# A change to a kernel

A Trainium2 kernel in raw Bass. Each change is traced through the code before it is run; then its result is given, and at the end why.

## The inputs

From the reference program:

~~~python
D_MODEL = 1024
BATCH = 1
SEQ = 512
DEPTH = 2
DEC_BATCH = 1
DEC_SEQ = 256
PAST_LEN = 128
N_MIXERS = 2
N_A = (DEPTH + 1) // 2
N_B = DEPTH // 2
CHUNK = 64
EPS = 1e-6
MLSTM_HEADS = 4
MLSTM_QK = D_MODEL // 2
MLSTM_V = D_MODEL
MLSTM_DK = MLSTM_QK // MLSTM_HEADS
MLSTM_DV = MLSTM_V // MLSTM_HEADS
MLSTM_IN = 2 * MLSTM_QK + 2 * MLSTM_V + 4 * MLSTM_HEADS
M_INIT = -1e30
GLA_HEADS = 4
GLA_K = D_MODEL // 2
GLA_V = D_MODEL
GLA_DK = GLA_K // GLA_HEADS
GLA_DV = GLA_V // GLA_HEADS
GLA_RANK = 16
GLA_TAU = 16.0
GLA_IN = 2 * GLA_K + 2 * GLA_V + 2 * GLA_RANK
D_FF = ((8 * D_MODEL // 3 + 255) // 256) * 256
kernel_name = "bidir_mlstm_gla_hybrid_encoder"
_drawn_inputs = setup_inputs
def setup_inputs(seed: int = 0) -> dict:
    key = jax.random.key(seed)
    ks = jax.random.split(key, 20)
    f32 = jnp.float32
    nrm = lambda k, s, sc: jax.random.normal(k, s, f32) * sc
    gate_offset = jnp.repeat(jnp.array([0.0, 3.0, 0.0, 3.0], f32), MLSTM_HEADS)
    return {
        "x_prompt": nrm(ks[0], (BATCH, SEQ, D_MODEL), 1.0),
        "x_sample": nrm(ks[1], (DEC_BATCH, DEC_SEQ, D_MODEL), 1.0),
        "norm_mix_g": 1.0 + nrm(ks[2], (DEPTH, D_MODEL), 0.02),
        "norm_ffn_g": 1.0 + nrm(ks[3], (DEPTH, D_MODEL), 0.02),
        "norm_final_g": 1.0 + nrm(ks[4], (D_MODEL,), 0.02),
        "mlstm_w_in": nrm(ks[5], (N_A, D_MODEL, MLSTM_IN), D_MODEL ** -0.5),
        "mlstm_b_gate": gate_offset + nrm(ks[6], (N_A, 4 * MLSTM_HEADS), 0.1),
        "mlstm_head_g": 1.0 + nrm(ks[7], (N_A, MLSTM_V), 0.02),
        "mlstm_w_out": nrm(ks[8], (N_A, MLSTM_V, D_MODEL), MLSTM_V ** -0.5),
        "gla_w_in": nrm(ks[9], (N_B, D_MODEL, GLA_IN), D_MODEL ** -0.5),
        "gla_w_a2": nrm(ks[10], (N_B, 2, GLA_RANK, GLA_K), GLA_RANK ** -0.5),
        "gla_b_a": nrm(ks[11], (N_B, 2, GLA_K), 0.1),
        "gla_head_g": 1.0 + nrm(ks[12], (N_B, GLA_V), 0.02),
        "gla_w_out": nrm(ks[13], (N_B, GLA_V, D_MODEL), GLA_V ** -0.5),
        "ffn_w_gu": nrm(ks[14], (DEPTH, D_MODEL, 2 * D_FF), D_MODEL ** -0.5),
        "ffn_w_down": nrm(ks[15], (DEPTH, D_FF, D_MODEL), D_FF ** -0.5),
    }
def setup_inputs(seed=0):
    import zlib
    import numpy as np
    out = dict(_drawn_inputs(seed))
    spreads = {}
    factors = {'norm_ffn_g': 2.774,
     'norm_final_g': 2.872,
     'mlstm_head_g': 3.997,
     'gla_b_a': 2.954,
     'gla_head_g': 6.312}
    for name, (base, spread) in spreads.items():
        noise = np.random.default_rng([zlib.crc32(name.encode()), seed]).standard_normal(out[name].shape)
        drawn = base * np.exp(spread * noise) if base else spread * noise
        out[name] = __import__('jax').numpy.asarray(drawn.astype(out[name].dtype))
    for name, factor in factors.items():
        out[name] = (out[name] * factor).astype(out[name].dtype)
    return out
~~~

## The kernel

This version passes the check below. Parts that the changes do not touch are left out, as marked.

~~~python
from contextlib import ExitStack
import concourse.bass as bass
from concourse import mybir
F32 = mybir.dt.float32
F32R = mybir.dt.float32r
ALU = mybir.AluOpType
ACT = mybir.ActivationFunctionType
P = 128
SEQS = (512, 256)
T = sum(SEQS)
HT = T // 2
TT = T // P
D = 1024
KC = D // P
NH = 4
DK = 128
DV = 256
QK = NH * DK
DFF = 2816
W = 256
EPS = 1e-6
M_INIT = -1e30
GLA_TAU = 16.0
RANK = 16
PIVOT = P // 2 - 1
BLOCKS = (8, 8, 6)
PAIRS = 25
# ... lines 28 to 34 stand in the diff
LAST_T = (3, 3, 3, 3, 5, 5)
OUTS = [(0, 0), (0, 1), (0, 2), (0, 3), (1, 3), (1, 2), (1, 1), (1, 0), (0, 4), (0, 5), (1, 5), (1, 4)]
TURN_AT, SCORES_AT = (4, 6), 7
OUT_BANKS = [6 + i % 2 for i in range(12 * NH)]
GATE_BANK = 4
MAXIMA_AT = (1, 4, 8)
MAXIMA_BANKS = [(7, 6, 5)] + [(5, 5, 5)] * (NH - 1)
# ... lines 42 to 46 left out
KEY_BANK = (7, 3)
# ... lines 48 to 61 left out
def build(nc, x_prompt, x_sample, norm_mix_g, norm_ffn_g, norm_final_g,
# ... lines 63 to 65 left out
    w_in = [w[0].rearrange("(k p) n -> p k n", p=P) for w in (mlstm_w_in, gla_w_in)]
# ... lines 67 to 69 left out
    with ExitStack() as ctx:
        def sb(name, shape, dt=F32, to=ctx):
            return to.enter_context(nc.sbuf_tensor(name, shape, dt))
        def sem(name):
            return ctx.enter_context(nc.semaphore(name))
# ... lines 75 to 80 left out
        xT = sb("xT", [P, KC, T])
# ... lines 82 to 91 left out
        raw, w_hi, w_lo = zip(slot_0, slot_1)
        decay, hs_m = (decay_0, decay_1), (hs_m0, hs_m1)
        x_keep = nc.dram_tensor("x_keep", [P, KC, T], F32).ap()
        ht = sb("ht", [P, 4, HT])
# ... lines 96 to 100 left out
        rstd = sb("rstd", [P, 2, HT])
        sq_sum = sb("sq_sum", [P, 2, HT])
# ... lines 103 to 107 left out
        ones = sb("ones", [P, P])
        ident = sb("ident", [P, P])
        with ExitStack() as r:
            vec_rows = sb("vec_rows", [64, P], F32, r)
            cols = sb("cols", [P, TT, 100], F32, r)
            gate_raw = sb("gate_raw", [P, KC, 2 * RANK], F32, r)
        w_a2 = sb("w_a2", [96, 2, QK], F32R)
        vec = sb("vec", [P, 64])
        gate_bias = sb("gate_bias", [P, 1])
# ... lines 117 to 119 left out
        eps_col = sb("eps_col", [P, 1])
        x_sq = sb("x_sq", [P, TT])
        rms = sb("rms", [P, 2, TT])
# ... lines 123 to 125 left out
        h_hi = sb("h_hi", [P, KC, T], F32R)
        h_lo = sb("h_lo", [P, KC, T], F32R)
        state = sb("state", [P, 2, DV])
        hs_g = [sb("hs_g0", [P, TT, DV]), hs_g1]
# ... lines 130 to 132 left out
        HV = 2 * T + TT * (DV + 1)
        HR = -(-HV // 4) * 4
        with ExitStack() as r:
            xs = sb("xs", [P, TT, D], F32, r)
# ... lines 137 to 142 left out
        with ExitStack() as r:
            g_hi = sb("g_hi", [P, KC, P], F32R, r)
            g_lo = sb("g_lo", [P, KC, P], F32R, r)
            with ExitStack() as r2:
                g_pre = sb("g_pre", [100, T], F32, r2)
                g_soft = sb("g_soft", [100, T], F32, r2)
                g_log = sb("g_log", [64, T], F32, r2)
                g_cum = sb("g_cum", [64, T], F32, r2)
                g_cols = sb("g_cols", [P, T], F32, r2)
            with ExitStack() as r2:
                sg = sb("sg", [P, 4, HT], F32, r2)
                at = sb("at", [P, 4, HT], F32, r2)
                w_a2_raw = sb("w_a2_raw", [96, 2, QK], F32, r2)
        o_gate = sb("o_gate", [P, KC, T])
        bank = [ctx.enter_context(nc.psum_tensor(f"bank{i}", [P, 512], F32)) for i in range(8)]
        q_of = [qkv[:, h, 0:T] for h in range(NH)]
        k_of = [qkv[:, h, T:2 * T] for h in range(NH)]
        v_all = qkv[:, :, 2 * T:HV].rearrange("p h (t n) -> p h t n", t=TT)
        y_hi = [y_parts[:, c // 2, (c % 2) * T:(c % 2 + 1) * T] for c in range(KC)]
        y_lo = [y_parts[:, c // 2, (2 + c % 2) * T:(3 + c % 2) * T] for c in range(KC)]
# ... lines 163 to 169 stand in the diff
        y_stored = sem("y_stored")
        x_kept = sem("x_kept")
        x_back = [sem(f"x_back{i}") for i in range(4)]
        consts = sem("consts")
        vec_t, vec_ready = sem("vec_t"), sem("vec_ready")
# ... lines 175 to 181 stand in the diff
        ht_ready, hi_ready, lo_ready = sem("ht_ready"), sem("hi_ready"), sem("lo_ready")
        gw_zero, gw_hi, gw_lo = sem("gw_zero"), sem("gw_hi"), sem("gw_lo")
        gate_mm, gate_rows = sem("gate_mm"), sem("gate_rows")
        gate_act, gate_dve = sem("gate_act"), sem("gate_dve")
        cols_t, cols_ready = sem("cols_t"), sem("cols_ready")
        v_ones = sem("v_ones")
        a_hi_done, a_ready = sem("a_hi_done"), sem("a_ready")
        st_ready, cm_ready, exp_done, mask_done, p_ready = (
            sem("st_ready"), sem("cm_ready"), sem("exp_done"), sem("mask_done"), sem("p_ready"))
        pv_ready, den_step, fin_done = sem("pv_ready"), sem("den_step"), sem("fin_done")
# ... lines 192 to 197 left out
        a_mm, a_taken, a_masked, a_summed = sem("a_mm"), sem("a_taken"), sem("a_masked"), sem("a_summed")
        a2_zero, a2_split, rows_hi = sem("a2_zero"), sem("a2_split"), sem("rows_hi")
        kt_ready, kt_taken, u_ready, first_state, state_step = (
            sem("kt_ready"), sem("kt_taken"), sem("u_ready"), sem("first_state"), sem("state_step"))
        o_mm = sem("o_mm")
        gate_done = sem("gate_done")
        fin_scaled, last_sq, tok_sum, rms_done, rms_inv, fin_t = (
            sem("fin_scaled"), sem("last_sq"), sem("tok_sum"), sem("rms_done"), sem("rms_inv"), sem("fin_t"))
        fin_copied = [sem(f"fin_copied{i}") for i in range(2)]
        halves = [slice(0, HT), slice(HT, T)]
# ... lines 208 to 233 stand in the diff
                sp.dma_start(gate_bias[at_p:at_p + 4, :],
                             mlstm_b_gate[0, c:c + 4].rearrange("(p a) -> p a", a=1)).then_inc(bias_loaded, 16)
            def keep_x(L):
                sp.wait_ge(ht_ready, NORM_S[2 * L] + 16)
                sp.dma_start(x_keep[:, :, :], xT[:, :, :]).then_inc(x_kept, 16)
            def bring_x(n):
                sp.dma_start(xT[:, 2 * n:2 * n + 2, :], x_keep[:, 2 * n:2 * n + 2, :]).then_inc(x_back[n], 16)
            def load_gate(L, h):
                n = 2 * (PAIRS * L + PO) + h
                sp.wait_ge(w_lo_ready, n if h else n - 1)
# ... lines 244 to 302 left out
        def _(pe):
            def mm(out, lhsT, rhs, start, stop):
                return nc.tensor.matmul(out, lhsT, rhs, start=start, stop=stop)
            def side_by_side(groups, parts, half, kdim, before=None, k_from=0, k_end=True):
                r_hi, r_lo = parts
                lasts = []
                for k in range(k_from, kdim):
                    if before is not None:
                        before(k)
                    r0, r1 = r_hi(k)[:, halves[half]], r_lo(k)[:, halves[half]]
                    end = k == kdim - 1 and k_end
                    for out, wh, wl in groups:
                        mm(out, wh(k), r0, k == 0, False)
                        mm(out, wh(k), r1, False, False)
                        last = mm(out, wl(k), r0, False, end)
                        if end:
                            lasts.append(last)
                return lasts
            h_of = (lambda k: h_hi[:, k, :]), (lambda k: h_lo[:, k, :])
            y_of = (lambda k: y_hi[k]), (lambda k: y_lo[k])
            a_of = (lambda k: a_hi[:, k, :]), (lambda k: a_lo[:, k, :])
            def tile_begin(q, s):
                pe.wait_ge(w_lo_ready, 2 * q + s + 1)
                pe.wait_ge(taken[s], 4 * q)
            def of_tile(s, g):
                cs = slice(g % 2 * P, (g % 2 + 1) * P)
                return bank[4 * s + g][:, 0:HT], lambda k: w_hi[s][:, k, cs], lambda k: w_lo[s][:, k, cs]
            def tile_group(s, g, parts, kdim, before=None):
                last, = side_by_side([of_tile(s, g)], parts, g // 2, kdim, before)
                last.then_inc(mm_done[s], 1)
            def tile_seq(q, s, parts, kdim, before=(None,) * 4, hook=None):
                hook = hook or {}
                tile_begin(q, s)
                for g in range(4):
                    tile_group(s, g, parts, kdim, before[g])
# ... lines 338 to 347 stand in the diff
                    pe.wait_ge(lo_ready, NORM_S[e] + 8 * half + k + 1)
                return before
# ... lines 350 to 374 stand in the diff
                return before
            def first_out(L, g, k0, k1):
                for last in side_by_side([of_tile(0, g)], y_of, g // 2, k1, y_before(L, g // 2), k0, k1 == KC):
                    last.then_inc(mm_done[0], 1)
            def gate_filler(q0):
                at = [0]
                def fill(n):
                    for _ in range(n):
                        unit, step = divmod(at[0], 3 * KC)
                        h, g = divmod(unit, 4)
                        k, part = divmod(step, 3)
                        if step == 0:
# ... lines 387 to 390 left out
                            else:
                                before = unit - 1
                                pe.wait_ge(taken[before // 4 % 2], 4 * (q0 + PO + before // 8) + before % 4 + 1)
                        cs = slice(g % 2 * P, (g % 2 + 1) * P)
# ... lines 395 to 486 left out
            def gla(q0):
# ... lines 488 to 604 left out
                pe.wait_ge(taken[1], 4 * (q0 + POUT))
                pe.wait_ge(a_taken, 3 * NH)
                return lambda g: turn(NH - 1, g, 4 + g)
# ... lines 608 to 643 stand in the diff
                    pe.wait_ge(a2_split, 2)
                    pe.wait_ge(taken[0], 4 * (q0 + PK) + 4)
                    logit(0, 0, 0, 3)
                    pe.wait_ge(taken[1], 4 * (q0 + PK) + 4)
                    logit(0, 0, 1, 7)
                for i in range(2):
                    for s in range(2):
                        tile_begin(i + q0 + PVAL, s)
                        for t in range(TT):
                            out = bank[4 * s + t // 2][:, (t % 2) * W:(t % 2 + 1) * W]
                            ts = slice(t * P, (t + 1) * P)
                            for k in range(KC):
                                mm(out, h_hi[:, k, ts], w_hi[s][:, k, :], k == 0, False)
                                mm(out, h_lo[:, k, ts], w_hi[s][:, k, :], False, False)
                                last = mm(out, h_hi[:, k, ts], w_lo[s][:, k, :], False, k == KC - 1)
# ... lines 659 to 718 left out
                        def before(k):
                            pe.wait_ge(a_ready, f0 + 4 * (k // 2) + 2 * half + k % 2 + 1)
# ... lines 721 to 736 left out
            for half in range(2):
# ... lines 738 to 747 left out
                for t in range(3 * half, 3 * half + 3):
                    for hf in range(2):
# ... lines 750 to 755 left out
                        for c in range(4):
                            last = nc.tensor.transpose(bank[1 + n % 4][:, c * P:(c + 1) * P],
# ... lines 758 to 760 left out
        def _(act):
            def split(q, s, wait=True):
                act.wait_ge(raw_loaded[s], 16 * (q + 1))
                if wait:
                    act.wait_ge(mm_done[s], 4 * q)
                nc.scalar.copy(w_hi[s][:, :, :], raw[s][:, :, :]).then_inc(w_hi_ready, 1)
            def split_gate(L, h):
                n = PAIRS * L + PO
                act.wait_ge(raw_loaded[h % 2], 16 * (n + h // 2 + 1))
                act.wait_ge(mm_done[(h + 1) % 2 if h else 0], 4 * (n + (h + 1) // 2))
                nc.scalar.copy(w_hi[0][:, :, :], raw[0][:, :, :]).then_inc(w_hi_ready, 1)
            def take_gate(L, u):
                h, g = divmod(u, 4)
# ... lines 774 to 780 stand in the diff
            def high(s, out):
                act.wait_ge(ht_ready, s + 1)
                nc.scalar.copy(out, ht[:, s % 4, :]).then_inc(hi_ready, 1)
            def log_exp_table():
                nc.scalar.preload_act_table_set("natural_log_exp_and_others")
            def norm_rstd(e, half):
                act.wait_ge(ss_done, 2 * e + half + 1)
                nc.scalar.activation(rstd[:, half, :], bank[3 * half][:, 0:HT], ACT.Ln,
                                     bias=eps_col[:, 0:1], scale=1.0 / D).then_inc(ln_done, 1)
                act.wait_ge(ln_done, 2 * e + half + 1)
                nc.scalar.activation(rstd[:, half, :], rstd[:, half, :], ACT.Exp, scale=-0.5).then_inc(rstd_done, 1)
            def norm_high(e, half, chunks=range(KC)):
# ... lines 793 to 798 stand in the diff
                norm_rstd(e, 1)
                norm_high(e, 1)
            def y_high(L, h, g):
                high(Y_S[L] + 4 * h + g, y_hi[2 * h + g % 2][:, halves[g // 2]])
            def take(q, s, g, b=None):
                act.wait_ge(mm_done[s], 4 * q + (g + 1))
                return bank[4 * s + g if b is None else b][:, 0:HT]
            def head_norm(h, hs, order, taken):
                for n, t in enumerate(order):
# ... lines 808 to 810 left out
                    nc.scalar.activation(junk[:, :], hs[:, t, :], ACT.Square,
                                         accum_out=head_sq[:, h % 2, t:t + 1]).then_inc(hsq_done, 1)
                act.wait_ge(hsq_done, TT * (h + 1))
                nc.scalar.activation(head_rstd[:, h % 2, :], head_sq[:, h % 2, :], ACT.Ln,
                                     bias=eps_col[:, 0:1], scale=1.0 / DV).then_inc(hln_done, 1)
                act.wait_ge(hln_done, h + 1)
                nc.scalar.activation(head_rstd[:, h % 2, :], head_rstd[:, h % 2, :], ACT.Exp,
                                     scale=-0.5).then_inc(hrstd_done, 1)
# ... lines 819 to 821 left out
            def mlstm():
# ... lines 823 to 842 left out
                for h in range(NH):
# ... lines 844 to 855 left out
                    else:
                        act.wait_ge(mm_done[1], 4 * POUT)
# ... lines 858 to 869 stand in the diff
                    order = (3, 2, 1, 0, 5, 4)
                    head_norm(h, hs_m[h % 2], order,
# ... lines 872 to 875 left out
            def softplus(h, d, out):
                n = 2 * h + d
                act.wait_ge(z_abs, n + 1)
                nc.scalar.activation(out, out, ACT.Exp).then_inc(z_exp, 1)
# ... lines 880 to 897 left out
            def gla():
# ... lines 899 to 936 left out
                for h in range(NH):
# ... lines 938 to 969 left out
                    else:
# ... lines 971 to 977 left out
                        act.wait_ge(mm_done[1], 4 * (PAIRS + POUT))
                        split(PAIRS + POUT, 0)
                        gate_function(1, h)
                        output_norm(h, 1)
                        output_norm(h, 2)
# ... lines 983 to 1015 stand in the diff
                            h = 2 * s + g % 2
                            src = take(q, s, g)
                            dst = (k_of if kind else q_of)[h][:, halves[g // 2]]
                            ins = nc.scalar.mul(dst, src, 1.0 if kind else float(DK) ** -0.5)
                            ins.then_inc(taken[s], 1)
                            if s == 1 and g == 0:
# ... lines 1022 to 1043 stand in the diff
                split(q0 + PVAL, 1)
                take_values(0, 0)
                split(q0 + PVAL + 1, 0)
                take_values(0, 1)
                split(q0 + PVAL + 1, 1)
                if L == 1:
                    exponentials(0, 0)
                    softplus(0, 1, ht[:, 2:4, :])
# ... lines 1052 to 1108 left out
        def _(dve):
            V = nc.vector
            def split(q, s):
                dve.wait_ge(w_hi_ready, 2 * q + s + 1)
                V.tensor_tensor(w_lo[s][:, :, :], raw[s][:, :, :], w_hi[s][:, :, :].bitcast(F32),
                                ALU.subtract).then_inc(w_lo_ready, 1)
# ... lines 1115 to 1121 left out
            def norm_half(e, half, chunks=range(KC)):
                dve.wait_ge(rstd_done, 2 * e + half + 1)
                for c in chunks:
                    s = NORM_S[e] + 8 * half + c
                    ring(s)
                    V.scalar_tensor_tensor(out=ht[:, s % 4, :], in0=xT[:, c, halves[half]], scalar=gain[e][:, c:c + 1],
                                           in1=rstd[:, half, :], op0=ALU.mult, op1=ALU.mult).then_inc(ht_ready, 1)
# ... lines 1129 to 1267 left out
            def gla():
# ... lines 1269 to 1343 left out
                split(PAIRS + POUT, 1)
            V.memset(ones[:, :], 1.0).then_inc(consts, 1)
            V.memset(eps_col[:, :], EPS).then_inc(consts, 1)
            dve.wait_ge(consts, 4)
            V.tensor_tensor(sel[:, :], ident[0:100, 0:36], ident[0:100, 64:100], ALU.add)
# ... lines 1349 to 1389 stand in the diff
                    dve.wait_ge(rows_hi, half + 3)
                    V.tensor_tensor(dst[64:96, :], src[64:96, :], dst[64:96, :].bitcast(F32), ALU.subtract
                                    ).then_inc(gate_rows, 1)
            for L in range(2):
# ... lines 1394 to 1405 stand in the diff
                    dve.wait_ge(gate_act, 3)
                    step(V.scalar_tensor_tensor(out=g_log[0:36, :], in0=g_pre[64:100, :], scalar=0.0,
                                                in1=g_soft[64:100, :], op0=ALU.min, op1=ALU.subtract))
                    dve.wait_ge(gate_dve, 1)
                    for p in (slice(0, 36), slice(32, 36)):
                        for n_s, (a, b) in enumerate(((0, SEQS[0]), (SEQS[0], T))):
                            ts = slice(a, b) if p.start == 0 else slice(b - 1, a - 1 if a else None, -1)
                            step(V.tensor_tensor_scan(g_cum[p, ts], ones[p, 0:1].to_broadcast([p.stop - p.start, b - a]),
                                                      g_log[p, ts], 0.0, ALU.mult, ALU.add))
                        dve.wait_ge(gate_dve, 3 if p.start == 0 else 5)
# ... lines 1416 to 1418 left out
                    for p in (slice(0, 36), slice(32, 36)):
                        for a, b in ((0, SEQS[0]), (SEQS[0], T)):
                            ts = slice(a, b) if p.start == 0 else slice(b - 1, a - 1 if a else None, -1)
                            step(V.tensor_tensor_scan(g_soft[p, ts], ones[p, 0:1].to_broadcast([p.stop - p.start, b - a]),
                                                      g_cols[p, ts], M_INIT, ALU.mult, ALU.max))
                        dve.wait_ge(gate_dve, 8 if p.start == 0 else 10)
                    step(V.tensor_tensor(g_log[0:36, :], g_cum[0:36, :], g_soft[0:36, :], ALU.add))
                    V.memset(rows_m[32:64, :].bitcast(mybir.dt.uint32), 0).then_inc(rows_hi, 1)
                    dve.wait_ge(rows_hi, 1)
                    V.tensor_copy(rows_m[0:36, :], g_soft[0:36, :]).then_inc(rows_hi, 1)
# ... lines 1429 to 1434 stand in the diff
                    log_gates(0, d, flat[:, 0:T], flat[:, T:2 * T], b0_sum[:, d, :])
                    pivots(0, d, b0_sum[:, d, :])
                if L == 1:
                    logits(0, 0, (3, 7), [ht[:, 0, :], ht[:, 1, :]])
# ... lines 1439 to 1542 left out
        def _(pool):
# ... lines 1544 to 1557 left out
            def norm_low(e, half):
                for c in range(KC):
                    low(NORM_S[e] + 8 * half + c, h_lo[:, c, halves[half]], h_hi[:, c, halves[half]])
# ... lines 1561 to 1575 left out
            def causal(ap, d, tiles, done):
                sign = 1 if d == 0 else -1
                pat = [[sign, P]] if tiles == 1 else [[0, tiles], [sign, P]]
                G.affine_select(out=ap, in_=ap, pattern=pat, compare_op=ALU.is_ge, fill=0.0, base=0,
                                channel_multiplier=-sign).then_inc(done, 1)
            def mlstm():
                def masks(h, piece):
                    for k, (d, j) in enumerate(PIECES[piece]):
# ... lines 1584 to 1589 stand in the diff
                    if h + 1 < NH:
                        masks(h + 1, 0)
                        masks(h + 1, 1)
# ... lines 1593 to 1598 stand in the diff
                        y_low(0, h - 1, 2)
                        y_low(0, h - 1, 3)
                for g in range(4):
                    y_low(0, NH - 1, g)
            def gla():
                def scale_qk(h, d):
                    for i, (part, of) in enumerate(((qe, q_of), (ke, k_of))[:2 if h else 1]):
                        pool.wait_ge(e_ready, 6 * h + 3 * d + i + 2)
                        p = part[:, h % 2, d, :]
                        G.tensor_tensor(p, p, of[h], ALU.mult).then_inc(qk_ready, 1)
# ... lines 1609 to 1626 left out
            G.memset(ident[:, :], 0.0).then_inc(sq_mul, 1)
            pool.wait_ge(sq_mul, 1)
            G.affine_select(out=ident[:, :], in_=ident[:, :], compare_op=ALU.not_equal, fill=1.0, base=0,
                            pattern=[[-1, P]], channel_multiplier=1).then_inc(consts, 1)
            G.memset(gate_bias[:, :], 0.0).then_inc(consts, 1)
            G.memset(den[:, :], 0.0).then_inc(a_ready, 4)
# ... lines 1633 to 1640 stand in the diff
                squares(q0 + POUT, 2 * L + 1)
                for b, nb in enumerate(BLOCKS):
                    with pool.Fori(0, nb // 2) as i:
                        q = i + q0 + PGU[b]
                        f = i + (FFP * L + sum(BLOCKS[:b]) // 2)
                        for g in range(4):
                            c = bass.ds(i * 2 + g % 2, 1)
                            hs = halves[g // 2]
                            src = at[:, g:g + 1, :]
# ... lines 1650 to 1678 left out
~~~

## The check

Each version is built for the chip and then run in the instruction-level simulator with its race detector on. The run must end, and the outputs must be finite and agree with the reference within bounds. A version can fail by a data race, a semaphore race, a deadlock, NaN or inf, wrong values, a read of memory that it has not written, or a refusal by the build. The simulator fills memory that was never written with NaN and refuses most reads of bytes that still belong to an earlier tile.

## Change 1, to the kernel above

~~~diff
--- before.py
+++ after.py
@@ -28,7 +28,7 @@
 PQ, PK, PVAL, PO, POUT = 0, 1, 2, 4, 6
 PGU, PDN = (8, 14, 20), (12, 18, 23)
 FFP = sum(BLOCKS) // 2
-X_BANK = [(1, 2, 3, 4, 5, 6, 7, 1), (5, 6, 7, 2, 3, 5, 6, 7)]
+RING = (2, 3, 5, 6)
 NORM_S = (0, 32, 48, 80)
 Y_S = (16, 64)
 FIRST_T = (0, 0, 0, 0, 4, 4)
@@ -163,7 +163,8 @@
         gain = [vec[:, 8 * e:8 * e + 8] for e in range(5)]
         head_g = [vec[:, 40:48], vec[:, 48:56]]
         b_a = vec[:, 56:64]
-        x_loaded = [sem(f"x_loaded{t}") for t in range(TT)]
+        x_loaded = [sem(f"x_loaded{i}") for i in range(4)]
+        first_raw, first_hi, first_lo = sem("first_raw"), sem("first_hi"), sem("first_lo")
         vec_loaded, bias_loaded, a2_loaded = sem("vec_loaded"), sem("bias_loaded"), sem("a2_loaded")
         gate_w_loaded = sem("gate_w_loaded")
         raw_loaded = [sem(f"raw_loaded{s}") for s in range(2)]
@@ -175,7 +176,7 @@
         w_hi_ready, w_lo_ready = sem("w_hi_ready"), sem("w_lo_ready")
         mm_done = [sem(f"mm_done{s}") for s in range(2)]
         taken = [sem(f"taken{s}") for s in range(2)]
-        x_t, x_taken = sem("x_t"), sem("x_taken")
+        x_t, rcol_done, gate_scaled, o_scaled = sem("x_t"), sem("rcol_done"), sem("gate_scaled"), sem("o_scaled")
         x_sq_done, x_diag = sem("x_sq_done"), sem("x_diag")
         sq_mul, sq_acc = sem("sq_mul"), sem("sq_acc")
         ss_done, ln_done, rstd_done = sem("ss_done"), sem("ln_done"), sem("rstd_done")
@@ -208,26 +209,21 @@
         block = ctx.enter_context(nc.Block())
         @block.sync
         def _(sp):
-            def load_x(t):
-                src = x_prompt[0, t * P:(t + 1) * P, :] if t < 4 else x_sample[0, (t - 4) * P:(t - 3) * P, :]
-                sp.dma_start(xs[:, t, :], src).then_inc(x_loaded[t], 16)
-            load_x(0)
-            load_x(1)
-            load_x(2)
-            srcs = [norm_mix_g[0], norm_ffn_g[0], norm_mix_g[1], norm_ffn_g[1], norm_final_g,
-                    mlstm_head_g[0], gla_head_g[0]]
-            for i, src in enumerate(srcs):
-                sp.dma_start(vec_rows[8 * i:8 * i + 8, :], src.rearrange("(c p) -> c p", p=P)).then_inc(vec_loaded, 16)
-            sp.dma_start(vec_rows[56:64, :], gla_b_a[0].rearrange("d (h p) -> (d h) p", p=P)).then_inc(vec_loaded, 16)
+            def load_x(half, part):
+                cs = slice(512 * part, 512 * (part + 1))
+                for t in range(3 * half, 3 * half + 3):
+                    src = x_prompt[0, t * P:(t + 1) * P, cs] if t < 4 else x_sample[0, (t - 4) * P:(t - 3) * P, cs]
+                    sp.dma_start(xs[:, t, cs], src).then_inc(x_loaded[2 * half + part], 16)
             def load_w(q, s, src, wait=True):
                 if wait:
                     sp.wait_ge(w_lo_ready, 2 * q + s - 1)
                 sp.dma_start(raw[s][:, 0:src.shape[1], :], src).then_inc(raw_loaded[s], 16)
-            sp.dma_start(gate_raw[:, :, 0:16], w_in[0][:, :, 3072:3088]).then_inc(gate_w_loaded, 16)
-            load_w(0, 0, w_in[0][:, :, 0:W], wait=False)
-            load_x(3)
-            load_x(4)
-            load_x(5)
+            load_x(0, 0)
+            sp.dma_start(raw[0][:, 0:4, :], w_in[0][:, 0:4, 0:W]).then_inc(first_raw, 16)
+            load_x(0, 1)
+            sp.dma_start(raw[0][:, 4:8, :], w_in[0][:, 4:8, 0:W]).then_inc(raw_loaded[0], 16)
+            load_x(1, 0)
+            load_x(1, 1)
             load_w(0, 1, w_in[0][:, :, W:2 * W], wait=False)
             sp.wait_ge(consts, 4)
             for at_p, c in ((0, 0), (32, 8), (64, 4), (96, 12)):
@@ -338,10 +334,7 @@
                     if g in hook:
                         hook[g]()
             def sum_squares(e, half):
-                if e == 0:
-                    pe.wait_ge(x_diag, 3 * (half + 1))
-                else:
-                    pe.wait_ge(sq_acc, 16 * e - 2 + 2 * half)
+                pe.wait_ge(sq_acc, 16 * e - 2 + 2 * half)
                 mm(bank[3 * half][:, 0:HT], ones[:, :], sq_sum[:, half, :], True, True).then_inc(ss_done, 1)
             def parts_of(e, half):
                 def before(k):
@@ -350,25 +343,60 @@
             pe.wait_ge(consts, 4)
             pe.wait_ge(vec_loaded, 16 * 8)
             nc.tensor.transpose(bank[7][:, 0:64], vec_rows[:, :], ident[0:64, 0:64]).then_inc(vec_t, 1)
-            def x_chunks(half):
+            def x_chunk(i):
+                half, c = divmod(i, 8)
+                pe.wait_ge(x_loaded[2 * half + c // 4], 48)
+                if i >= 4:
+                    pe.wait_ge(ht_ready, i - 3)
                 for t in range(3):
-                    pe.wait_ge(x_loaded[3 * half + t], 16)
-                for c in range(KC):
-                    j = 8 * half + c
-                    if j == 6:
+                    last = nc.tensor.transpose(bank[RING[i % 4]][:, t * P:(t + 1) * P],
+                                               xs[:, 3 * half + t, c * P:(c + 1) * P], ident[:, :])
+                last.then_inc(x_t, 1)
+            def spread_rstd(half):
+                pe.wait_ge(x_diag, 3 * (half + 1))
+                if half:
+                    pe.wait_ge(rstd_done, 1)
+                mm(bank[7][:, 0:HT], ones[:, :], sq_sum[:, half, :], True, True).then_inc(ss_done, 1)
+            def opening():
+                def gates(half):
+                    return bank[4 + half][:, 0:HT], lambda k: g_hi[:, k, :], lambda k: g_lo[:, k, :]
+                def before_0(k):
+                    if k:
+                        for i in {1: (4,), 2: (5,), 3: (6,), 4: (7,), 5: (8, 9), 6: (10, 11), 7: (12, 13)}[k]:
+                            x_chunk(i)
+                    if k == 7:
                         pe.wait_ge(vec_ready, 1)
-                    if j == 7:
-                        pe.wait_ge(x_taken, 1)
-                    if half:
-                        pe.wait_ge(x_taken, max(8, j - 4))
-                    for t in range(3):
-                        last = nc.tensor.transpose(bank[X_BANK[half][c]][:, t * P:(t + 1) * P],
-                                                   xs[:, 3 * half + t, c * P:(c + 1) * P], ident[:, :])
-                    last.then_inc(x_t, 1)
-                    if j == 3:
-                        sum_squares(0, 0)
-            x_chunks(0)
-            x_chunks(1)
+                        spread_rstd(0)
+                    if k == 4:
+                        pe.wait_ge(w_lo_ready, 1)
+                    pe.wait_ge(lo_ready, k + 1)
+                def before_1(k):
+                    if k == 3:
+                        spread_rstd(1)
+                    pe.wait_ge(lo_ready, 8 + k + 1)
+                for i in range(4):
+                    x_chunk(i)
+                pe.wait_ge(gw_lo, 2)
+                pe.wait_ge(first_lo, 1)
+                lasts = side_by_side([of_tile(0, 0), of_tile(0, 1), gates(0)], h_of, 0, KC, before_0)
+                lasts[2].then_inc(gate_mm, 1)
+                for last in lasts[:2]:
+                    last.then_inc(mm_done[0], 1)
+                pe.wait_ge(gate_scaled, 1)
+                x_chunk(14)
+                x_chunk(15)
+                tile_begin(0, 1)
+                tile_group(1, 0, h_of, KC)
+                pe.wait_ge(ht_ready, 16)
+                lasts = side_by_side([of_tile(0, 2), of_tile(0, 3), gates(1)], h_of, 1, KC, before_1)
+                lasts[2].then_inc(gate_mm, 1)
+                for last in lasts[:2]:
+                    last.then_inc(mm_done[0], 1)
+                pe.wait_ge(gate_scaled, 2)
+                tile_group(1, 1, h_of, KC)
+                tile_group(1, 2, h_of, KC)
+                pe.wait_ge(rstd_done, 2)
+                tile_group(1, 3, h_of, KC)
             def y_before(L, half):
                 def before(k):
                     pe.wait_ge(lo_ready, Y_S[L] + 4 * (k // 2) + 2 * half + k % 2 + 1)
@@ -608,36 +636,26 @@
             for L in range(2):
                 q0 = PAIRS * L
                 e = 2 * L
-                pe.wait_ge(gw_lo, L + 2)
-                def gates_and(half, gs=()):
+                def gates_and(half, gs):
                     gates = (bank[4 + half][:, 0:HT], lambda k: g_hi[:, k, :], lambda k: g_lo[:, k, :])
-                    of_half = parts_of(e, half)
-                    def before(k):
-                        if L == 0 and half == 0 and k == 2:
-                            pe.wait_ge(x_taken, 13)
-                            sum_squares(0, 1)
-                        of_half(k)
-                    lasts = side_by_side([gates] + [of_tile(0, g) for g in gs], h_of, half, KC, before)
+                    lasts = side_by_side([gates] + [of_tile(0, g) for g in gs], h_of, half, KC, parts_of(e, half))
                     lasts[0].then_inc(gate_mm, 1)
                     for last in lasts[1:]:
                         last.then_inc(mm_done[0], 1)
-                tile_begin(q0, 0)
                 if L == 0:
-                    pe.wait_ge(x_taken, 8)
-                    pe.wait_ge(ln_done, 1)
-                gates_and(0, (0, 1))
-                if L == 1:
+                    opening()
+                else:
+                    pe.wait_ge(gw_lo, 3)
+                    tile_begin(q0, 0)
+                    gates_and(0, (0, 1))
                     sum_squares(e, 1)
-                tile_begin(q0, 1)
-                pe.wait_ge(gate_rows, 2 * L + 1)
-                tile_group(1, 0, h_of, KC)
-                if L == 0:
-                    pe.wait_ge(x_taken, 16)
-                    pe.wait_ge(ln_done, 2)
-                gates_and(1, (2, 3))
-                pe.wait_ge(gate_rows, 2 * L + 2)
-                for g in range(1, 4):
-                    tile_group(1, g, h_of, KC)
+                    tile_begin(q0, 1)
+                    pe.wait_ge(gate_rows, 3)
+                    tile_group(1, 0, h_of, KC)
+                    gates_and(1, (2, 3))
+                    pe.wait_ge(gate_rows, 4)
+                    for g in range(1, 4):
+                        tile_group(1, g, h_of, KC)
                 for s in range(2):
                     tile_seq(q0 + PK, s, h_of, KC)
                 if L == 1:
@@ -774,7 +792,10 @@
                 src = take(PAIRS * L + PO + h // 2, h % 2, g, GATE_BANK)
                 nc.scalar.copy(o_gate[:, 2 * h + g % 2, halves[g // 2]], src).then_inc(taken[h % 2], 1)
             def gate_function(L, h):
-                act.wait_ge(taken[h % 2], 4 * (PAIRS * L + PO + h // 2 + 1))
+                if L:
+                    act.wait_ge(taken[h % 2], 4 * (PAIRS + PO + h // 2 + 1))
+                else:
+                    act.wait_ge(o_scaled, 2 * (h + 1))
                 o = o_gate[:, 2 * h:2 * h + 2, :]
                 nc.scalar.activation(o, o, ACT.Silu if L else ACT.Sigmoid).then_inc(gate_done, 1)
                 log_exp_table()
@@ -793,6 +814,7 @@
                 for c in chunks:
                     high(NORM_S[e] + 8 * half + c, h_hi[:, c, halves[half]])
             def norm(e, q):
+                log_exp_table()
                 norm_rstd(e, 0)
                 norm_high(e, 0)
                 split(q, 1)
@@ -858,12 +880,12 @@
                         split(POUT, 0)
                         y_high(0, h - 1, 0)
                         y_high(0, h - 1, 1)
-                    gate_function(0, h)
                     if more:
                         decays(h + 1, 2)
                     if h:
                         y_high(0, h - 1, 2)
                         y_high(0, h - 1, 3)
+                    gate_function(0, h)
                     if more:
                         take_gate(0, 4 * h + 4)
                         take_gate(0, 4 * h + 5)
@@ -983,33 +1005,78 @@
                 split(PAIRS + POUT, 1)
                 for g in range(4):
                     y_high(1, NH - 1, g)
-            def input_squares(half):
-                for t in range(3 * half, 3 * half + 3):
-                    act.wait_ge(x_loaded[t], 16)
-                    if t:
-                        act.wait_ge(x_sq_done, t)
-                    nc.scalar.activation(w_hi[1][:, 0:D // W, :], xs[:, t, :].rearrange("p (k n) -> p k n", n=W),
-                                         ACT.Square, accum_out=x_sq[:, t:t + 1]).then_inc(x_sq_done, 1)
+            for i, src in enumerate([norm_mix_g[0], None, norm_ffn_g[0], norm_mix_g[1], norm_ffn_g[1], norm_final_g,
+                                     mlstm_head_g[0], gla_head_g[0], gla_b_a[0]]):
+                if i == 1:
+                    act.dma_start(gate_raw[:, :, 0:16], w_in[0][:, :, 3072:3088]).then_inc(gate_w_loaded, 16)
+                    continue
+                e = i - (i > 1)
+                src = src.rearrange("(c p) -> c p", p=P) if i < 8 else src.rearrange("d (h p) -> (d h) p", p=P)
+                act.dma_start(vec_rows[8 * e:8 * e + 8, :], src).then_inc(vec_loaded, 16)
+            def x_high(i):
+                half, c = divmod(i, 8)
+                act.wait_ge(ht_ready, i + 1)
+                nc.scalar.mul(h_hi[:, c, halves[half]], xT[:, c, halves[half]], gain[0][:, c:c + 1]
+                              ).then_inc(hi_ready, 1)
+            def input_square(t):
+                if t:
+                    act.wait_ge(x_sq_done, t)
+                act.wait_ge(x_loaded[2 * (t // 3)], 48)
+                act.wait_ge(x_loaded[2 * (t // 3) + 1], 48)
+                nc.scalar.activation(hs_g[0][:, 0:4, :], xs[:, t, :].rearrange("p (k n) -> p k n", n=DV), ACT.Square, accum_out=x_sq[:, t:t + 1]).then_inc(x_sq_done, 1)
+            def token_rstd(half):
+                ts = slice(3 * half, 3 * half + 3)
+                act.wait_ge(x_sq_done, 3 * (half + 1))
+                nc.scalar.activation(rms[:, 0, ts], x_sq[:, ts], ACT.Ln, bias=eps_col[:, 0:1], scale=1.0 / D
+                                     ).then_inc(ln_done, 1)
+                act.wait_ge(ln_done, half + 1)
+                nc.scalar.activation(rms[:, 0, ts], rms[:, 0, ts], ACT.Exp, scale=-0.5).then_inc(rcol_done, 1)
+            log_exp_table()
             act.wait_ge(consts, 4)
-            input_squares(0)
+            act.wait_ge(vec_ready, 1)
+            x_high(0)
+            x_high(1)
+            act.wait_ge(first_raw, 16)
+            nc.scalar.copy(w_hi[0][:, 0:4, :], raw[0][:, 0:4, :]).then_inc(first_hi, 1)
             act.wait_ge(gate_w_loaded, 16)
             act.wait_ge(gw_zero, 1)
             for a in range(2):
                 src = gate_raw[:, :, 8 * a:8 * a + 8].rearrange("p k (b r) -> p k b r", b=2)
                 dst = g_hi[:, :, :].rearrange("p k (b a r) -> p k b a r", b=2, a=2)[:, :, :, a, 0:4]
                 nc.scalar.copy(dst, src).then_inc(gw_hi, 1)
-            norm_rstd(0, 0)
-            split(0, 0, wait=False)
-            norm_high(0, 0, range(4))
-            input_squares(1)
-            norm_high(0, 0, range(4, 8))
-            act.wait_ge(x_sq_done, TT)
+            x_high(2)
+            x_high(3)
+            x_high(4)
+            act.wait_ge(raw_loaded[0], 16)
+            nc.scalar.copy(w_hi[0][:, 4:8, :], raw[0][:, 4:8, :]).then_inc(w_hi_ready, 1)
+            for i in range(3):
+                x_high(5 + i)
+                input_square(i)
+            token_rstd(0)
+            x_high(8)
+            x_high(9)
             split(0, 1, wait=False)
-            norm_rstd(0, 1)
-            norm_high(0, 1)
+            for i in range(3):
+                x_high(10 + 2 * i)
+                x_high(11 + 2 * i)
+                input_square(3 + i)
+            token_rstd(1)
             for L in range(2):
                 q0 = PAIRS * L
-                for kind in range(2):
+                if L == 0:
+                    split(1, 0)
+                    act.wait_ge(gate_rows, 2)
+                    nc.scalar.activation(g_soft[64:100, :], g_pre[64:100, :], ACT.Abs).then_inc(gate_act, 1)
+                    act.wait_ge(gate_act, 1)
+                    nc.scalar.activation(g_soft[64:100, :], g_soft[64:100, :], ACT.Exp, scale=-1.0).then_inc(gate_act, 1)
+                    act.wait_ge(gate_act, 2)
+                    nc.scalar.activation(g_soft[64:100, :], g_soft[64:100, :], ACT.Ln,
+                                         bias=ones[64:100, 0:1]).then_inc(gate_act, 1)
+                    split(1, 1)
+                    split(2, 0)
+                    act.wait_ge(gate_dve, 11)
+                    nc.scalar.activation(g_cols[64:100, :], g_log[0:36, :], ACT.Exp, scale=-1.0).then_inc(gate_act, 1)
+                for kind in range(2 * L):
                     q = q0 + kind
                     for s in range(2):
                         for g in range(4):
@@ -1022,22 +1089,19 @@
                                 split(q + 1, 0)
                     if kind == 0:
                         split(q + 1, 1)
-                if L == 0:
-                    act.wait_ge(gate_rows, 2)
-                    nc.scalar.activation(g_soft[64:100, :], g_pre[64:100, :], ACT.Abs).then_inc(gate_act, 1)
-                    act.wait_ge(gate_act, 1)
-                    nc.scalar.activation(g_soft[64:100, :], g_soft[64:100, :], ACT.Exp, scale=-1.0).then_inc(gate_act, 1)
-                    act.wait_ge(gate_act, 2)
-                    nc.scalar.activation(g_soft[64:100, :], g_soft[64:100, :], ACT.Ln,
-                                         bias=ones[64:100, 0:1]).then_inc(gate_act, 1)
-                    act.wait_ge(gate_dve, 11)
-                    nc.scalar.activation(g_cols[64:100, :], g_log[0:36, :], ACT.Exp, scale=-1.0).then_inc(gate_act, 1)
                 if L == 1:
                     log_exp_table()
                     softplus(0, 0, ht[:, 2:4, :])
                 def take_values(i, s):
                     for g in range(3):
                         act.wait_ge(mm_done[s], 4 * (q0 + PVAL + i) + (g + 1 + (g == 2)))
+                        if L == 0:
+                            for t in range(2 * g, 2 * g + 2):
+                                last = nc.scalar.mul(v_all[:, 2 * i + s, t, 0:DV],
+                                                     bank[4 * s + g][:, (t % 2) * DV:(t % 2 + 1) * DV],
+                                                     rms[:, 0, t:t + 1])
+                            last.then_inc(taken[s], 2 if g == 2 else 1)
+                            continue
                         nc.scalar.copy(v_all[:, 2 * i + s, 2 * g:2 * g + 2, 0:DV],
                                        bank[4 * s + g][:, :].rearrange("p (t n) -> p t n", t=2)
                                        ).then_inc(taken[s], 2 if g == 2 else 1)
@@ -1349,41 +1413,71 @@
             dve.wait_ge(vec_t, 1)
             V.tensor_copy(vec[:, :], bank[7][:, 0:64]).then_inc(vec_ready, 1)
             dve.wait_ge(vec_ready, 1)
-            def input_sums(half):
+            def x_chunk(i):
+                half, c = divmod(i, 8)
+                dve.wait_ge(x_t, i + 1)
+                V.tensor_copy(xT[:, c, halves[half]], bank[RING[i % 4]][:, 0:HT]).then_inc(ht_ready, 1)
+            def x_low(i):
+                dve.wait_ge(ht_ready, i + 1)
+                dve.wait_ge(hi_ready, i + 1)
+                V.scalar_tensor_tensor(out=h_lo[:, i, halves[0]], in0=xT[:, i, halves[0]], scalar=gain[0][:, i:i + 1],
+                                       in1=h_hi[:, i, halves[0]].bitcast(F32), op0=ALU.mult, op1=ALU.subtract
+                                       ).then_inc(lo_ready, 1)
+            def diagonal(half):
+                dve.wait_ge(rcol_done, half + 1)
                 for t in range(3):
-                    dve.wait_ge(x_sq_done, 3 * half + t + 1)
                     V.tensor_scalar(sq_sum[:, half, t * P:(t + 1) * P], ident[:, :],
-                                    x_sq[:, 3 * half + t:3 * half + t + 1], None, ALU.mult).then_inc(x_diag, 1)
-            def input_chunks(half, chunks=range(KC)):
-                for c in chunks:
-                    dve.wait_ge(x_t, 8 * half + c + 1)
-                    V.tensor_copy(xT[:, c, halves[half]], bank[X_BANK[half][c]][:, 0:HT]).then_inc(x_taken, 1)
-            input_sums(0)
-            input_chunks(0)
+                                    rms[:, 0, 3 * half + t:3 * half + t + 1], None, ALU.mult).then_inc(x_diag, 1)
+            def take_rstd(half):
+                dve.wait_ge(ss_done, half + 1)
+                V.tensor_copy(rstd[:, half, :], bank[7][:, 0:HT]).then_inc(rstd_done, 1)
+                dve.wait_ge(rstd_done, half + 1)
+            def take_scaled(kind, s, g):
+                dve.wait_ge(mm_done[s], 4 * kind + (g + 1))
+                dst = (k_of if kind else q_of)[2 * s + g % 2][:, halves[g // 2]]
+                V.scalar_tensor_tensor(out=dst, in0=bank[4 * s + g][:, 0:HT], scalar=1.0 if kind else float(DK) ** -0.5,
+                                       in1=rstd[:, g // 2, :], op0=ALU.mult, op1=ALU.mult).then_inc(taken[s], 1)
+            x_chunk(0)
+            x_chunk(1)
+            x_low(0)
+            x_chunk(2)
+            x_low(1)
+            dve.wait_ge(first_hi, 1)
+            V.tensor_tensor(w_lo[0][:, 0:4, :], raw[0][:, 0:4, :], w_hi[0][:, 0:4, :].bitcast(F32), ALU.subtract
+                            ).then_inc(first_lo, 1)
             for a in range(2):
                 dve.wait_ge(gw_hi, a + 1)
                 src = gate_raw[:, :, 8 * a:8 * a + 8].rearrange("p k (b r) -> p k b r", b=2)
                 hi = g_hi[:, :, :].rearrange("p k (b a r) -> p k b a r", b=2, a=2)[:, :, :, a, 0:4]
                 lo = g_lo[:, :, :].rearrange("p k (b a r) -> p k b a r", b=2, a=2)[:, :, :, a, 0:4]
                 V.tensor_tensor(lo, src, hi.bitcast(F32), ALU.subtract).then_inc(gw_lo, 1)
-            dve.wait_ge(x_taken, 8)
-            norm_half(0, 0, range(4))
-            input_chunks(1, range(3))
-            split(0, 0)
-            norm_half(0, 0, range(4, 6))
-            input_chunks(1, range(3, 5))
-            input_sums(1)
-            norm_half(0, 0, range(6, 8))
-            input_chunks(1, range(5, 8))
-            dve.wait_ge(x_taken, 16)
+            x_chunk(3)
+            x_low(2)
+            x_low(3)
+            x_chunk(4)
+            dve.wait_ge(w_hi_ready, 1)
+            V.tensor_tensor(w_lo[0][:, 4:8, :], raw[0][:, 4:8, :], w_hi[0][:, 4:8, :].bitcast(F32), ALU.subtract
+                            ).then_inc(w_lo_ready, 1)
+            x_low(4)
+            for i in range(5, 8):
+                x_chunk(i)
+                x_low(i)
+            diagonal(0)
+            for i in range(8, 12):
+                x_chunk(i)
             split(0, 1)
-            norm_half(0, 1, range(4))
+            x_chunk(12)
+            x_chunk(13)
+            take_rstd(0)
             def gates_taken(L, half):
                 dve.wait_ge(gate_mm, 2 * L + half + 1)
                 if L == 0:
+                    pre = g_pre[0:100, halves[half]]
+                    V.tensor_tensor(pre, bank[4 + half][0:100, 0:HT], rstd[0:100, half, :], ALU.mult
+                                    ).then_inc(gate_scaled, 1)
                     dve.wait_ge(bias_loaded, 64)
-                    V.tensor_scalar(g_pre[0:100, halves[half]], bank[4 + half][0:100, 0:HT],
-                                    gate_bias[0:100, 0:1], None, ALU.add).then_inc(gate_rows, 1)
+                    dve.wait_ge(gate_scaled, half + 1)
+                    V.tensor_scalar(pre, pre, gate_bias[0:100, 0:1], None, ALU.add).then_inc(gate_rows, 1)
                 else:
                     src, dst = bank[4 + half][:, 0:HT], rows_g[:, halves[half]]
                     V.tensor_copy(dst, src[0:96, :]).then_inc(rows_hi, 1)
@@ -1394,12 +1488,21 @@
                 q0 = PAIRS * L
                 if L == 0:
                     gates_taken(0, 0)
-                    norm_half(0, 1, range(4, 8))
-                gates_taken(L, 1)
-                split(q0 + 1, 0)
-                split(q0 + 1, 1)
-                split(q0 + 2, 0)
-                if L == 0:
+                    x_chunk(14)
+                    x_chunk(15)
+                    diagonal(1)
+                    take_rstd(1)
+                    dve.wait_ge(x_sq_done, TT)
+                    take_scaled(0, 0, 0)
+                    take_scaled(0, 0, 1)
+                    take_scaled(0, 1, 0)
+                    gates_taken(0, 1)
+                    take_scaled(0, 0, 2)
+                    take_scaled(0, 0, 3)
+                    split(1, 0)
+                    for g in range(1, 4):
+                        take_scaled(0, 1, g)
+                    split(1, 1)
                     def step(ins):
                         ins.then_inc(gate_dve, 1)
                     one = ones[0:36, 0:1]
@@ -1429,6 +1532,16 @@
                     dve.wait_ge(rows_hi, 2)
                     V.tensor_tensor(rows_m[64:100, :], g_soft[0:36, :], rows_m[0:36, :].bitcast(F32), ALU.subtract)
                     V.memset(v_all[:, :, :, DV:DV + 1], 1.0).then_inc(v_ones, 1)
+                    for g in range(4):
+                        take_scaled(1, 0, g)
+                    split(2, 0)
+                    for g in range(4):
+                        take_scaled(1, 1, g)
+                else:
+                    gates_taken(1, 1)
+                    split(q0 + 1, 0)
+                    split(q0 + 1, 1)
+                    split(q0 + 2, 0)
                 def first_gates(d):
                     flat = ht[:, :, :].rearrange("p a n -> p (a n)")
                     minus_abs(0, d, flat[:, 0:T], flat[:, T:2 * T])
@@ -1584,6 +1697,11 @@
                         pool.wait_ge(exp_done, 12 * h + 4 * piece + k + 1)
                         c = OFF[d, j] + (0 if d == 0 else span(d, j)[1] - P)
                         causal(decay[h % 2][:, d, c:c + P], d, 1, mask_done)
+                def scale_gate(h):
+                    pool.wait_ge(taken[h % 2], 4 * (PO + h // 2 + 1))
+                    for c in range(2 * h, 2 * h + 2):
+                        G.tensor_tensor(o_gate[:, c, :], o_gate[:, c, :], rstd[:, :, :].rearrange("p a n -> p (a n)"),
+                                        ALU.mult).then_inc(o_scaled, 1)
                 for piece in range(3):
                     masks(0, piece)
                 for h in range(NH):
@@ -1593,6 +1711,7 @@
                     if h:
                         y_low(0, h - 1, 0)
                         y_low(0, h - 1, 1)
+                    scale_gate(h)
                     if h + 1 < NH:
                         masks(h + 1, 2)
                     if h:
@@ -1633,8 +1752,16 @@
             G.memset(g_cols[:, :], 0.0)
             G.memset(g_hi[:, :, :].bitcast(mybir.dt.uint32), 0)
             G.memset(g_lo[:, :, :].bitcast(mybir.dt.uint32), 0).then_inc(gw_zero, 1)
-            for half in range(2):
-                norm_low(0, half)
+            pool.wait_ge(lo_ready, 8)
+            for c in range(KC):
+                pool.wait_ge(ht_ready, 8 + c + 1)
+                pool.wait_ge(hi_ready, 8 + c + 1)
+                G.tensor_scalar(ht[:, c % 4, :], xT[:, c, halves[1]], gain[0][:, c:c + 1], None, ALU.mult
+                                ).then_inc(sq_mul, 1)
+                sq_steps[0] += 1
+                pool.wait_ge(sq_mul, sq_steps[0])
+                G.tensor_tensor(h_lo[:, c, halves[1]], ht[:, c % 4, :], h_hi[:, c, halves[1]].bitcast(F32),
+                                ALU.subtract).then_inc(lo_ready, 1)
             for L in range(2):
                 q0 = PAIRS * L
                 (gla if L else mlstm)()
~~~

### Trace

1. Hunks in order.
 - `X_BANK` becomes `RING = (2, 3, 5, 6)`.
 - `x_loaded` shrinks to four; `first_raw/hi/lo`, `rcol_done`, `gate_scaled`, `o_scaled` are added and `x_taken` goes.
 - SP loads xs in four pieces of three DMAs and `raw[0]` in two halves.
 - PE: `sum_squares` loses its e == 0 branch; `x_chunk`, `spread_rstd` (bank 7) and `opening` (banks 0, 1, 4, then 2, 3, 5, then 4 to 7) are new; the L loop branches.
 - ACT: `gate_function` waits on `o_scaled` and moves; `norm` preloads a table; vector loads move to its queue; `x_high`, `input_square` (scratch `hs_g[0]`) and `token_rstd` (`rms`) are new; q/k scaling leaves ACT for L = 0; values are scaled by `rms`.
 - DVE: `x_chunk`, `x_low`, `diagonal`, `take_rstd`, `take_scaled`, a two-step `gates_taken`.
 - Pool: `scale_gate`, and the low part of half 1 through `ht`.

2. Algebra. h is now x·gain without rstd, so every layer-0 product of h needs rstd once. q and k get it in `take_scaled` (`in1=rstd[:, g // 2, :]`), gate rows in `gates_taken` before the bias, values per token by `rms[:, 0, t:t + 1]`, the output gate in `scale_gate` before Sigmoid. `spread_rstd` multiplies ones by diag(rms), so each column carries its token's rstd, copied to `rstd`. `h_lo` is x·gain − h_hi on either engine. All five consumers are covered.

3. Loads. Each `x_loaded` entry gets 3 × 16 = 48, and every wait is for 48. `first_raw` has one DMA; `raw_loaded[0]` gets 16 from the second half, so `split(1, 0)` still waits for 32. In the ACT list i = 1 is the gate load, then e = i − 1: i = 7 is `gla_head_g` at rows 48:56 and i = 8 is `gla_b_a` at 56:64. `vec_loaded` reaches 128.

4. Ring banks. `x_chunk(i)` for i ≥ 4 waits `ht_ready` ≥ i − 3, which is the copy of chunk i − 4: chunk 4 (bank 2) waits 1, chunk 9 (bank 3) waits 6, chunk 15 (bank 6) waits 12. Every ring reuse has its wait.

5. Other banks. Bank 7: `vec_ready` precedes `spread_rstd(0)`, `rstd_done` ≥ 1 precedes `spread_rstd(1)`, `rstd_done` ≥ 2 precedes `tile_group(1, 3)`. Bank 4: `gate_scaled` ≥ 1 precedes `tile_group(1, 0)`. Banks 2, 3, 5: `ht_ready` ≥ 16 precedes half 1. Bank 5 again: `gate_scaled` ≥ 2. Bank 6 was emptied by chunk 15. Interleaved groups have banks of their own, so a start flag clears no other group's bits; the Trainium skill's PSUM page makes that clearing bank-wide.

6. Could the opening deadlock? DVE chunks 0 and 1 let ACT do `x_high(0)`, `x_high(1)`; `x_low(0)`, chunk 2, `x_low(1)`, then `first_hi`, which ACT does next. `gw_hi` follows on ACT. Chunk 3 comes first, then lows 2, 3 need hi 3, 4; ACT needs only chunks 2, 3. PE passes `gw_lo` 2 and `first_lo` 1, and at k = 1 transposes chunk 4 before waiting lo ≥ 2.
 DVE chunk 4 lets `x_high(4)` go, then ACT's second weight copy, DVE's second `w_lo`, `w_lo_ready` = 1, which PE needs at k = 4. Chunk 7 is transposed at k = 4 before that wait.

7. Middle and end. `diagonal(0)` needs `rcol_done` 1, which needs `x_high(7)` (chunk 7, already copied) and three squares. Chunks 8, 9 come at PE k = 5, 10 and 11 at k = 6, 12 and 13 at k = 7 with `ht_ready` 9 and 10. DVE `split(0, 1)` needs ACT's split after `x_high(9)`; chunk 9 is copied earlier. `spread_rstd(0)` needs `x_diag` 3, done before chunk 8. `take_rstd(0)`, then gate_mm 1, `gate_scaled` 1, chunks 14, 15. `diagonal(1)` needs squares 3 to 5 after `x_high(15)`; PE's k = 3 gate needs `x_diag` 6 and not yet lo ≥ 12. No cycle appears.

8. Afterwards: DVE `split(1, 0)` needs ACT's after `mm_done[0]` = 4. `split(1, 1)` on ACT follows `gate_rows` 2 and `mm_done[1]` = 4, and all three remaining `tile_group(1, …)` waits are met. ACT's `split(2, 0)` needs `mm_done[0]` = 8; `tile_begin(1, 0)` needs `taken[0]` = 4, given by DVE earlier, and SP's reload needs `w_lo_ready` 3. `gate_dve` 11 does not depend on ACT's `split(2, 0)`. The circle stays open.

9. Semaphores with two incrementers. `lo_ready`: DVE gives 1 to 8, and Pool begins with `pool.wait_ge(lo_ready, 8)`. `taken[s]`: DVE gives 1 to 8; ACT's first value increment waits on `mm_done[s]` ≥ 9, issued behind `tile_begin(2, s)`, which waits `taken[s]` ≥ 8. `ln_done`, `ss_done`, `rstd_done`, `ht_ready` and `hi_ready` end at 2, 2, 2, 16, 16, as later formulas expect.

10. xs against qkv: the lines allocating qkv are left out; xs is released before them, so q/k may overlie it. `dve.wait_ge(x_sq_done, TT)` plus DVE's wait for `x_t` 16 cover both readers before `take_scaled`. The scratch `hs_g[0]` is a live top-level buffer; `x_sq_done` orders its rewrites. `vec_rows`, `cols` and `gate_raw` total 512 + 2400 + 1024 = 3936 bytes, under the 4096 of `w_a2` for layer 1, so early `vec`, `rms`, `x_sq` are clear.

11. Same-engine reads. ACT reads `rms` in `take_values` without waiting `rcol_done`. That chain runs `rcol_done` → DVE `diagonal(1)` → `x_diag` → PE → `mm_done`, which ACT waits on. `take_rstd`, `gates_taken`, `x_low` and `token_rstd` wait on their own increments. Pool waits `sq_mul` by `sq_steps`; its initial value is in left-out lines. The four `ht` slots use c % 4, matching the numbering of later ring users.

12. xT is now read also by ACT and Pool, while `keep_x` still waits only `ht_ready` 16. It only reads xT, so that adds no conflict. Later overwriters are left out; PE's layer-0 matmuls waited `lo_ready` 16, behind those reads.

13. `scale_gate(h)`: it waits for the four takes that `gate_function` used to wait for. rstd reaches Pool through `rstd_done` → PE → `mm_done` → ACT → `taken`. Two increments per head make 2(h + 1). On ACT, `y_high` 0 to 3 of h − 1 and `decays(h + 1, 2)` precede `gate_function(0, h)`; on Pool, `y_low` 0 and 1 precede `scale_gate`, `masks(h + 1, 2)` follows it. Nothing ahead of `scale_gate` appears to need `gate_function(h)`. rstd is next written by ACT in norm 1, behind its own `o_scaled` waits.

14. Operands: DVE reads one PSUM tensor plus SBUF rstd, Pool only SBUF, all from partition 0. The per-partition scale on `nc.scalar.mul` matches an ACTIVATE pointer scale.

15. Weighing: no fault was found in the printed lines. The riskiest new access is `take_scaled` writing q over possible xs space, closed by `dve.wait_ge(x_sq_done, TT)`. The remaining doubt lies in left-out lines, chiefly `sq_steps` and the mLSTM ordering. The forecast is a pass.

Verdict before the run: it passes the check (chance of passing: 77 in 100).

### Result

The version passed the check. It also gave the right result on a Trainium2 chip.

## Why change 1 passed

A near version failed with a data race:

~~~text
PsumBankConflict: PSUM bank conflict (core 0): Activation READ(bank2) and the earlier DVE READ(bank2) both use PSUM bank 2, partitions 0-31, and nothing orders them: the earlier instruction is DVE instruction #5 and engine Activation is only synchronized with DVE instructions through #4.
Prior Instruction I-9864 : DVE TensorCopy wait:S[x_t]>=1 out=[dt.float32@xT_set:[[6144, 128], [1, 384]]] in=[dt.float32@bank2_set:[[512, 128], [1, 384]]]  update:S[ht_ready]++1
[cut]
~~~

From that version to this one (the hunks that bear on the fault; 2 others are left out):

~~~diff
--- before.py
+++ after.py
@@ -349,5 +349,4 @@
                 if i >= 4:
                     pe.wait_ge(ht_ready, i - 3)
-                    pe.wait_ge(hi_ready, i - 3)
                 for t in range(3):
                     last = nc.tensor.transpose(bank[RING[i % 4]][:, t * P:(t + 1) * P],
@@ -390,5 +389,4 @@
                 tile_group(1, 0, h_of, KC)
                 pe.wait_ge(ht_ready, 16)
-                pe.wait_ge(hi_ready, 16)
                 lasts = side_by_side([of_tile(0, 2), of_tile(0, 3), gates(1)], h_of, 1, KC, before_1)
                 lasts[2].then_inc(gate_mm, 1)
@@ -1018,12 +1016,13 @@
             def x_high(i):
                 half, c = divmod(i, 8)
-                act.wait_ge(x_t, i + 1)
-                nc.scalar.mul(h_hi[:, c, halves[half]], bank[RING[i % 4]][:, 0:HT], gain[0][:, c:c + 1]
+                act.wait_ge(ht_ready, i + 1)
+                nc.scalar.mul(h_hi[:, c, halves[half]], xT[:, c, halves[half]], gain[0][:, c:c + 1]
                               ).then_inc(hi_ready, 1)
             def input_square(t):
-                junk_x = o_gate[:, :, :].rearrange("p k n -> p (k n)")[:, t * D:(t + 1) * D]
+                if t:
+                    act.wait_ge(x_sq_done, t)
                 act.wait_ge(x_loaded[2 * (t // 3)], 48)
                 act.wait_ge(x_loaded[2 * (t // 3) + 1], 48)
-                nc.scalar.activation(junk_x, xs[:, t, :], ACT.Square, accum_out=x_sq[:, t:t + 1]).then_inc(x_sq_done, 1)
+                nc.scalar.activation(hs_g[0][:, 0:4, :], xs[:, t, :].rearrange("p (k n) -> p k n", n=DV), ACT.Square, accum_out=x_sq[:, t:t + 1]).then_inc(x_sq_done, 1)
             def token_rstd(half):
                 ts = slice(3 * half, 3 * half + 3)
~~~

The fragile place is the ring banks 2, 3, 5 and 6. PE fills them, and both the `xT` copy and the first high part start from the same chunk.

In the near version `x_high` waited `act.wait_ge(x_t, i + 1)` and read `bank[RING[i % 4]]`. DVE's `x_chunk` waits on that same count and reads that same bank. The message names the pair: an Activation READ of bank 2 and DVE's TensorCopy behind `x_t>=1`, its instruction #5, with ACT synchronized only through #4. Chunk 0 lives in `RING[0]`, which is 2. The Trainium skill's PSUM page counts two reads by different engines on one bank and quadrant as a collision, so the message and the page agree.

Here `act.wait_ge(ht_ready, i + 1)` precedes a read of `xT[:, c, halves[half]]`. ACT no longer reads the ring chunks from PSUM, and DVE is their only reader there; ACT reads the ring banks only later, from `take_values` on. That makes PE's `pe.wait_ge(ht_ready, i - 3)` sufficient for reuse and `pe.wait_ge(ht_ready, 16)` sufficient before half 1, so the dropped `hi_ready` waits are not needed. `xT` is in SBUF, where that bank rule does not apply. The chip run also gave the right result.

The trace in hindsight. Step 4 bears on it: each ring reuse waits for DVE's copy of chunk i − 4. Step 12 adds that ACT reads `xT`. The trace never says outright that ACT must not read a ring bank beside DVE, and its last step named `take_scaled` as the riskiest access instead. Two wordings are loose. Step 1 puts banks 4 to 7 after 2, 3 and 5, while `tile_group(1, 0)` on bank 4 comes before them. In step 7 only square 5 follows `x_high(15)`; squares 3 and 4 follow `x_high(11)` and `x_high(13)`. Recounted: chunk 9 uses bank 3 and waits 6, chunk 15 uses bank 6 and waits 12, and 512 + 2400 + 1024 = 3936. Steps 10, 11 and 13 leaned on left-out lines: the place of qkv, the start value of `sq_steps`, and the mLSTM order. The pass settles those doubts for this version in the simulator.

To carry over. When a change lets a second engine consume a PSUM result, check that the two engines' accesses to that bank are ordered even if both only read. Reading the SBUF copy behind the copy's semaphore removes the pair and leaves one reader to wait for on reuse.
